# Reordering of tensor-engine and ScalarE work in the pooling mix phase and in the first group of the MLP phase

A Trainium2 kernel in raw Bass, reviewed for correctness before it was run.

## The reference

~~~python
import math
import jax, jax.numpy as jnp
from jax import lax
import numpy as np
D_MODEL = 1024
BATCH = 1
SEQ = 1024
DEPTH = 1
D_MIX = D_MODEL
D_ATTN = D_MIX // 2
D_POOL = D_MIX - D_ATTN
HEAD_DIM = 64
N_Q_HEADS = D_ATTN // HEAD_DIM
N_KV_HEADS = 2
Q_PER_KV = N_Q_HEADS // N_KV_HEADS
D_KV = N_KV_HEADS * HEAD_DIM
WINDOW = 128
BLOCK = 128
N_BUCKETS = 32
MAX_DISTANCE = 128
POOL_WINDOWS = (2, 4, 8, 16)
N_POOL_GROUPS = len(POOL_WINDOWS)
POOL_GROUP = D_POOL // N_POOL_GROUPS
D_IN = 2 * D_ATTN + 2 * D_KV + 2 * D_POOL
EPS = 1e-6
NEG = -1e30
def rmsnorm(x, g):
    xf = x.astype(jnp.float32)
    y = xf * lax.rsqrt(jnp.mean(xf * xf, axis=-1, keepdims=True) + EPS)
    return (y * g.astype(jnp.float32)).astype(x.dtype)
def t5_bucket(rel):
    nb = N_BUCKETS // 2
    max_exact = nb // 2
    ret = jnp.where(rel > 0, nb, 0)
    n = jnp.abs(rel)
    nf = jnp.maximum(n, 1).astype(jnp.float32)
    large = max_exact + (jnp.log(nf / max_exact) / math.log(MAX_DISTANCE / max_exact)
                         * (nb - max_exact)).astype(jnp.int32)
    large = jnp.minimum(large, nb - 1)
    return ret + jnp.where(n < max_exact, n, large)
def banded_attention(q, k, v, rel_bias, sink):
    B, S = q.shape[0], q.shape[1]
    nb = S // BLOCK
    qb = q.reshape(B, nb, BLOCK, N_KV_HEADS, Q_PER_KV, HEAD_DIM)
    pad = ((0, 0), (BLOCK, BLOCK), (0, 0), (0, 0))
    kp = jnp.pad(k, pad).reshape(B, nb + 2, BLOCK, N_KV_HEADS, HEAD_DIM)
    vp = jnp.pad(v, pad).reshape(B, nb + 2, BLOCK, N_KV_HEADS, HEAD_DIM)
    kw = jnp.concatenate([kp[:, :-2], kp[:, 1:-1], kp[:, 2:]], axis=2)
    vw = jnp.concatenate([vp[:, :-2], vp[:, 1:-1], vp[:, 2:]], axis=2)
    scale = HEAD_DIM ** -0.5
    s = jnp.einsum('bnqkgd,bnskd->bnkgqs', qb, kw).astype(jnp.float32) * scale
    qi = jnp.arange(BLOCK)[:, None]
    kj = jnp.arange(3 * BLOCK)[None, :]
    rel = (kj - BLOCK) - qi
    bias = rel_bias.astype(jnp.float32)[t5_bucket(rel)]
    bias = jnp.transpose(bias, (2, 0, 1)).reshape(N_KV_HEADS, Q_PER_KV, BLOCK, 3 * BLOCK)
    key_pos = jnp.arange(nb)[:, None] * BLOCK - BLOCK + jnp.arange(3 * BLOCK)[None, :]
    valid = (jnp.abs(rel) <= WINDOW)[None] & ((key_pos >= 0) & (key_pos < S))[:, None, :]
    s = jnp.where(valid[None, :, None, None], s + bias[None, None], NEG)
    sk = sink.astype(jnp.float32).reshape(1, 1, N_KV_HEADS, Q_PER_KV, 1, 1)
    m = jnp.maximum(jnp.max(s, axis=-1, keepdims=True), sk)
    p = jnp.exp(s - m)
    p = p / (jnp.sum(p, axis=-1, keepdims=True) + jnp.exp(sk - m))
    o = jnp.einsum('bnkgqs,bnskd->bnqkgd', p.astype(v.dtype), vw)
    return o.reshape(B, S, N_Q_HEADS * HEAD_DIM)
def multiscale_pool(u, pool_w, pool_scale):
    B, S, _ = u.shape
    uf = u.astype(jnp.float32)
    c = jnp.concatenate([jnp.zeros((B, 1, D_POOL), jnp.float32), jnp.cumsum(uf, axis=1)], axis=1)
    t = jnp.arange(S)
    outs = []
    for gi, w in enumerate(POOL_WINDOWS):
        left = w // 2
        right = w - 1 - left
        lo = jnp.maximum(t - left, 0)
        hi = jnp.minimum(t + right + 1, S)
        sl = slice(gi * POOL_GROUP, (gi + 1) * POOL_GROUP)
        cg = c[..., sl]
        mean = (cg[:, hi] - cg[:, lo]) / (hi - lo).astype(jnp.float32)[None, :, None]
        outs.append(mean - uf[..., sl])
    y = jnp.stack(outs, axis=2)
    y = jnp.einsum('bsgc,gcd->bsgd', y, pool_w.astype(jnp.float32)).reshape(B, S, D_POOL)
    return (y * pool_scale.astype(jnp.float32)).astype(u.dtype)
def first_inputs(seed: int = 0) -> dict:
    key = jax.random.key(seed)
    ks = jax.random.split(key, 10)
    f32 = jnp.float32
    x = jax.random.normal(ks[0], (BATCH, SEQ, D_MODEL), f32)
    pre_norm_g = 1.0 + 0.05 * jax.random.normal(ks[1], (DEPTH, D_MODEL), f32)
    w_in = jax.random.normal(ks[2], (DEPTH, D_MODEL, D_IN), f32) * D_MODEL ** -0.5
    rel_bias = 0.5 * jax.random.normal(ks[3], (N_BUCKETS, N_Q_HEADS), f32)
    attn_sink = 0.5 * jax.random.normal(ks[4], (DEPTH, N_Q_HEADS), f32)
    pool_w = jax.random.normal(ks[5], (DEPTH, N_POOL_GROUPS, POOL_GROUP, POOL_GROUP), f32) * POOL_GROUP ** -0.5
    pool_scale = 1.0 + 0.1 * jax.random.normal(ks[6], (DEPTH, D_POOL), f32)
    w_out = jax.random.normal(ks[7], (DEPTH, D_MIX, D_MODEL), f32) * D_MIX ** -0.5
    post_norm_g = 1.0 + 0.05 * jax.random.normal(ks[8], (DEPTH, D_MODEL), f32)
    return {"x": x, "pre_norm_g": pre_norm_g, "w_in": w_in, "rel_bias": rel_bias,
            "attn_sink": attn_sink, "pool_w": pool_w, "pool_scale": pool_scale,
            "w_out": w_out, "post_norm_g": post_norm_g}
def first_block(x, pre_norm_g, w_in, rel_bias, attn_sink, pool_w, pool_scale, w_out, post_norm_g):
    B, S, _ = x.shape
    splits = [D_ATTN, D_ATTN + D_KV, D_ATTN + 2 * D_KV,
              2 * D_ATTN + 2 * D_KV, 2 * D_ATTN + 2 * D_KV + D_POOL]
    for l in range(DEPTH):
        h = rmsnorm(x, pre_norm_g[l])
        proj = jnp.einsum('bsd,de->bse', h, w_in[l])
        q, k, v, g_a, u_p, g_p = jnp.split(proj, splits, axis=-1)
        q = q.reshape(B, S, N_Q_HEADS, HEAD_DIM)
        k = k.reshape(B, S, N_KV_HEADS, HEAD_DIM)
        v = v.reshape(B, S, N_KV_HEADS, HEAD_DIM)
        a = banded_attention(q, k, v, rel_bias, attn_sink[l]) * jax.nn.silu(g_a)
        p = multiscale_pool(u_p, pool_w[l], pool_scale[l]) * jax.nn.silu(g_p)
        mixed = jnp.einsum('bse,ed->bsd', jnp.concatenate([a, p], axis=-1), w_out[l])
        x = x + rmsnorm(mixed, post_norm_g[l])
    return x
CHUNK = 64
N_PREV_CHUNKS = 8
BAND_CHUNKS = N_PREV_CHUNKS + 1
N_HEADS = 16
D_ATTN_2 = N_HEADS * HEAD_DIM
D_CONV = D_MODEL
CONV_WIDTH = 3
MAX_REL = 256
D_FF = 4 * D_MODEL
N_BRANCHES = 2
NEG_INF = -1e30
def rms_norm(x, g):
    xf = x.astype(jnp.float32)
    y = xf * lax.rsqrt(jnp.mean(xf * xf, axis=-1, keepdims=True) + EPS)
    return (y * g.astype(jnp.float32)).astype(x.dtype)
def chunk_band(t):
    b, nc, c, h, dh = t.shape
    tp = jnp.pad(t, ((0, 0), (N_PREV_CHUNKS, 0), (0, 0), (0, 0), (0, 0)))
    band = jnp.stack([tp[:, o:o + nc] for o in range(BAND_CHUNKS)], axis=2)
    return band.reshape(b, nc, BAND_CHUNKS * c, h, dh)
def chunked_relpos_attention(q, k, v, q_norm_g, k_norm_g, rel_bias):
    b, s, _ = q.shape
    nc = s // CHUNK
    kw = BAND_CHUNKS * CHUNK
    q = rms_norm(q.reshape(b, nc, CHUNK, N_HEADS, HEAD_DIM), q_norm_g)
    k = rms_norm(k.reshape(b, nc, CHUNK, N_HEADS, HEAD_DIM), k_norm_g)
    v = v.reshape(b, nc, CHUNK, N_HEADS, HEAD_DIM)
    kb = chunk_band(k)
    vb = chunk_band(v)
    q_idx = jnp.arange(CHUNK)[:, None]
    k_idx = jnp.arange(kw)[None, :]
    dist = q_idx - k_idx + N_PREV_CHUNKS * CHUNK
    rel_idx = jnp.clip(dist, -MAX_REL, MAX_REL) + MAX_REL
    bias = rel_bias[:, rel_idx].astype(jnp.float32)
    key_chunk = jnp.arange(nc)[:, None] + (jnp.arange(kw) // CHUNK)[None, :] - N_PREV_CHUNKS
    valid = key_chunk >= 0
    scale = HEAD_DIM ** -0.5
    scores = jnp.einsum('bnqhd,bnkhd->bnhqk', q, kb).astype(jnp.float32) * scale
    scores = scores + bias[None, None]
    scores = jnp.where(valid[None, :, None, None, :], scores, NEG_INF)
    probs = jax.nn.softmax(scores, axis=-1).astype(vb.dtype)
    out = jnp.einsum('bnhqk,bnkhd->bnqhd', probs, vb)
    return out.reshape(b, s, D_ATTN_2)
def gated_short_conv(bg, cg, xc, conv_w, conv_b):
    s = xc.shape[1]
    u = cg * xc
    up = jnp.pad(u, ((0, 0), (CONV_WIDTH - 1, 0), (0, 0)))
    conv = conv_b + sum(conv_w[j] * up[:, j:j + s] for j in range(CONV_WIDTH))
    return bg * conv
def second_inputs(seed: int = 0) -> dict:
    key = jax.random.key(seed)
    ks = jax.random.split(key, 20)
    f32 = jnp.float32
    d_in = 3 * D_ATTN_2 + 3 * D_CONV
    return {
        "x": jax.random.normal(ks[0], (BATCH, SEQ, D_MODEL), f32),
        "norm1_g": 1.0 + 0.05 * jax.random.normal(ks[1], (D_MODEL,), f32),
        "w_in": jax.random.normal(ks[2], (D_MODEL, d_in), f32) * D_MODEL ** -0.5,
        "q_norm_g": 1.0 + 0.05 * jax.random.normal(ks[3], (HEAD_DIM,), f32),
        "k_norm_g": 1.0 + 0.05 * jax.random.normal(ks[4], (HEAD_DIM,), f32),
        "rel_bias": 0.5 * jax.random.normal(ks[5], (N_HEADS, 2 * MAX_REL + 1), f32),
        "conv_w": jax.random.normal(ks[6], (CONV_WIDTH, D_CONV), f32) * CONV_WIDTH ** -0.5,
        "conv_b": 0.02 * jax.random.normal(ks[7], (D_CONV,), f32),
        "w_attn_proj": jax.random.normal(ks[8], (D_ATTN_2, D_MODEL), f32) * D_ATTN_2 ** -0.5,
        "w_conv_proj": jax.random.normal(ks[9], (D_CONV, D_MODEL), f32) * D_CONV ** -0.5,
        "w_gate": jax.random.normal(ks[10], (D_MODEL, N_BRANCHES * D_MODEL), f32) * D_MODEL ** -0.5,
        "b_gate": 0.02 * jax.random.normal(ks[11], (N_BRANCHES * D_MODEL,), f32),
        "w_out": jax.random.normal(ks[12], (D_MODEL, D_MODEL), f32) * D_MODEL ** -0.5,
        "norm2_g": 1.0 + 0.05 * jax.random.normal(ks[13], (D_MODEL,), f32),
        "w_up": jax.random.normal(ks[14], (D_MODEL, D_FF), f32) * D_MODEL ** -0.5,
        "w_down": jax.random.normal(ks[15], (D_FF, D_MODEL), f32) * D_FF ** -0.5,
    }
def second_block(x, norm1_g, w_in, q_norm_g, k_norm_g, rel_bias, conv_w, conv_b,
              w_attn_proj, w_conv_proj, w_gate, b_gate, w_out, norm2_g, w_up, w_down):
    for _ in range(DEPTH):
        h = rms_norm(x, norm1_g)
        proj = jnp.einsum('bsd,de->bse', h, w_in)
        q, k, v, bg, cg, xc = jnp.split(
            proj,
            [D_ATTN_2, 2 * D_ATTN_2, 3 * D_ATTN_2,
             3 * D_ATTN_2 + D_CONV, 3 * D_ATTN_2 + 2 * D_CONV],
            axis=-1)
        y_attn = chunked_relpos_attention(q, k, v, q_norm_g, k_norm_g, rel_bias)
        y_conv = gated_short_conv(bg, cg, xc, conv_w, conv_b)
        y_attn = jnp.einsum('bse,ed->bsd', y_attn, w_attn_proj)
        y_conv = jnp.einsum('bse,ed->bsd', y_conv, w_conv_proj)
        gates = jax.nn.sigmoid(jnp.einsum('bsd,de->bse', h, w_gate) + b_gate)
        g_attn, g_conv = jnp.split(gates, 2, axis=-1)
        merged = g_attn * y_attn + g_conv * y_conv
        x = x + jnp.einsum('bsd,de->bse', merged, w_out)
        h2 = rms_norm(x, norm2_g)
        u = jnp.square(jax.nn.relu(jnp.einsum('bsd,df->bsf', h2, w_up)))
        x = x + jnp.einsum('bsf,fd->bsd', u, w_down)
    return x
def setup_inputs(seed=0):
    out = dict(first_inputs(seed))
    for name, value in second_inputs(seed + 1).items():
        if name != "x":
            out[name + "_2"] = value
    return out
def reference(
    x, pre_norm_g, w_in, rel_bias, attn_sink, pool_w, pool_scale, w_out, post_norm_g, norm1_g_2,
    w_in_2, q_norm_g_2, k_norm_g_2, rel_bias_2, conv_w_2, conv_b_2, w_attn_proj_2,
    w_conv_proj_2, w_gate_2, b_gate_2, w_out_2, norm2_g_2, w_up_2, w_down_2,
):
    x = first_block(
        x, pre_norm_g, w_in, rel_bias, attn_sink, pool_w, pool_scale, w_out, post_norm_g,
    )
    return second_block(
        x, norm1_g_2, w_in_2, q_norm_g_2, k_norm_g_2, rel_bias_2, conv_w_2, conv_b_2,
        w_attn_proj_2, w_conv_proj_2, w_gate_2, b_gate_2, w_out_2, norm2_g_2, w_up_2, w_down_2,
    )
_drawn_inputs = setup_inputs
def setup_inputs(seed=0):
    import zlib
    import numpy as np
    out = dict(_drawn_inputs(seed))
    spreads = {}
    factors = {'attn_sink': 8.0,
     'q_norm_g_2': 8.0,
     'k_norm_g_2': 8.0,
     'rel_bias_2': 3.345,
     'conv_b_2': 7.381,
     'b_gate_2': 8.0}
    for name, (base, spread) in spreads.items():
        noise = np.random.default_rng([zlib.crc32(name.encode()), seed]).standard_normal(out[name].shape)
        drawn = base * np.exp(spread * noise) if base else spread * noise
        out[name] = __import__('jax').numpy.asarray(drawn.astype(out[name].dtype))
    for name, factor in factors.items():
        out[name] = (out[name] * factor).astype(out[name].dtype)
    return out
~~~

## The kernel before

This version passed the check below.

Parts that the change does not touch are left out, as marked.

~~~python
import concourse.bass as bass
from concourse import mybir
from contextlib import ExitStack
import numpy as np
P = 128
T = 1024
NT = T // P
D = 1024
KB = D // P
CW = 256
HD = 64
EPS = 1e-6
NEG = -1e30
F32 = mybir.dt.float32
F32R = mybir.dt.float32r
ALU = mybir.AluOpType
ACT = mybir.ActivationFunctionType
AX = mybir.AxisListType
class Chain:
    def __init__(self, eng, sem, base=0):
        self.eng, self.sem, self.base, self.n = eng, sem, base, 0
    def __call__(self, ins):
# ... lines 23 to 32 left out
def program(nc, io, out):
    ctx = ExitStack()
    with ctx:
        def sb(stack, name, shape, dt=F32):
            return stack.enter_context(nc.sbuf_tensor(name, shape, dt))
        def sem(name):
            return ctx.enter_context(nc.semaphore(name))
        def dram(name, shape):
            return nc.dram_tensor(name, shape, F32, kind="Internal").ap()
# ... lines 42 to 60 left out
        ps = ctx.enter_context(nc.psum_tensor("ps", [P, 8, 512], F32))
# ... lines 62 to 73 left out
        W_GATE = seg(io["w_gate_2"], 0, 0, 8)
        W_AP = seg(io["w_attn_proj_2"], 0, 0, 4)
        seg(io["w_conv_proj_2"], 0, 0, 4)
        W_OUT2 = seg(io["w_out_2"], 0, 0, 4, wide=2)
        W_MLP = []
        for g in range(8):
            W_MLP.append((seg(io["w_up_2"], 0, 512 * g, 2), seg(io["w_down_2"], 512 * g, 0, 2, wide=1)))
        N_CHUNKS = segs[-1][1]
# ... lines 82 to 92 left out
        def load_weights(sp, first, last):
            for s0, s1, w, row0, col0, wide in segs:
                lo, hi = max(s0, first), min(s1, last)
                halves = wide == 2
                wv = [w[row0 + h * 512:row0 + h * 512 + (D // 2 if wide else D), :].rearrange("(k p) n -> p k n", p=P)
                      for h in range(2 if halves else 1)]
                def one(n, c):
                    if not (isinstance(n, int) and n == 0):
                        sp.wait_ge(split_done, n)
                    if wide:
                        h, col = (c % 2, c // 2) if halves else (0, c)
                        sp.dma_start(halved(w_raw), wv[h][:, :, col0 + 512 * col:col0 + 512 * (col + 1)]).then_inc(raw_in, 16)
                    else:
# ... lines 106 to 184 left out
        def phase_merge(start):
            GATES = 6
# ... lines 187 to 191 left out
            with ExitStack() as mem, nc.Block() as block:
# ... lines 193 to 221 left out
                def _(pe):
                    def unit(w, done, ready=None, release=False):
                        n, slot, psl = start + w // 2, slot_of(start + w // 2), (w + 2) % 4
                        if w % 2 == 0:
# ... lines 226 to 236 left out
                    for w in range(GATES):
                        if w >= 4:
                            pe.wait_ge(ev_gate, w - 3)
                        unit(w, mm_gate, None, w == GATES - 1)
                    for v in range(16):
                        if v < 4:
                            pe.wait_ge(ev_gate, v + 3)
                        else:
                            pe.wait_ge(ev_fm, u0 + v + 1)
                        unit(GATES + v, mm_fm, lo0 + v if v % 8 == 0 else None, v % 8 == 7)
                    high, low = halved(w_hi[slot_of(W_OUT2)]), halved(w_lo[slot_of(W_OUT2)])
                    pe.wait_ge(split_done, W_OUT2 + 1)
# ... lines 249 to 465 left out
        def phase_first():
            WIN, LEFT = 3 * P, 4
            BEFORE, AFTER = LEFT - 1, LEFT + WIN
            STEPS, PAIRS = 64, 4
            S_BANK, PT_BANK, KT_BANK = 0, 2, 6
            O_BANKS, G_BANKS, KV_BANKS = (4, 6), (7, 5), (4, 5)
            fills = []
            for chunk, fb, kind, index in ((1, 0, "q", 0), (1, 1, "q", 1), (2, 1, "a", 0), (2, 0, "q", 2), (3, 0, "a", 1),
                                           (3, 1, "p", 0), (4, 0, "q", 3), (4, 1, "a", 2), (5, 1, "p", 1), (5, 0, "a", 3),
                                           (6, 0, "p", 2), (6, 1, "p", 3)):
                for half in range(2):
                    fills.append((chunk, fb, kind, index, half))
            GROUPS = len(fills) * KB
            AHEAD = 6
# ... lines 480 to 500 left out
            with ExitStack() as mem, nc.Block() as block:
# ... lines 502 to 606 left out
                def _(pe):
# ... lines 608 to 632 left out
                    def fill(g0, g1):
                        for g in range(g0, g1):
                            x, k = g // KB, g % KB
                            chunk, fb, kind, index, half = fills[x]
                            if k == 0:
                                pe.wait_ge(split_done, chunk + 1)
# ... lines 639 to 642 left out
                                if x == 1:
                                    pe.wait_ge(v_lo, NT)
                            slot, cols, toks = chunk % 2, slice(fb * P, (fb + 1) * P), slice(half * 512, (half + 1) * 512)
                            last = three_passes(lambda _: ps[:, G_BANKS[x % 2], :], w_hi[slot][:, k, cols], w_lo[slot][:, k, cols],
                                                lambda _: a_hi[:, k, toks], lambda _: a_lo[:, k, toks],
# ... lines 648 to 719 left out
                def _(act):
# ... lines 721 to 735 left out
                    def kv_out(t):
# ... lines 737 to 741 left out
                        nc.scalar.activation(v_st[:, t, :, 0:HD], ps[:, bank, P:2 * P].rearrange("p (v d) -> p v d", d=HD),
                                             ACT.Copy).then_inc(v_hi, 1)
                    def k_high(half):
                        act.wait_ge(kt, 4 * half + 4)
                        toks = slice(half * 512, (half + 1) * 512)
                        for kv in range(2):
                            for side in range(2):
# ... lines 749 to 751 left out
                    def fill_out(x):
                        chunk, fb, kind, index, half = fills[x]
                        toks, bank = slice(half * 512, (half + 1) * 512), G_BANKS[x % 2]
                        act.wait_ge(mm_g, x + 1)
                        if kind == "q":
                            if index >= 2:
                                act.wait_ge(scored, 16 * (index - 2) + 8 * (half + 1))
                            for j in range(2):
                                rows = slice(j * HD, (j + 1) * HD)
# ... lines 761 to 821 left out
                def _(dve):
# ... lines 823 to 852 left out
                    def v_low(t):
                        dve.wait_ge(v_hi, t + 1)
                        nc.vector.tensor_tensor(v_st[:, t, :, HD:P],
                                                ps[:, KV_BANKS[t % 2], P:2 * P].rearrange("p (v d) -> p v d", d=HD),
                                                v_st[:, t, :, 0:HD].bitcast(F32), ALU.subtract).then_inc(v_lo, 1)
                    def k_low(half):
                        dve.wait_ge(khi, half + 1)
                        toks = slice(half * 512, (half + 1) * 512)
                        for kv in range(2):
                            rows = slice(kv * HD, (kv + 1) * HD)
# ... lines 863 to 866 left out
                    def q_low(x):
                        chunk, fb, kind, index, half = fills[x]
                        toks, bank = slice(half * 512, (half + 1) * 512), G_BANKS[x % 2]
                        dve.wait_ge(qhi, 2 * index + half + 1)
                        for j in range(2):
                            rows, other = slice(j * HD, (j + 1) * HD), slice((1 - j) * HD, (2 - j) * HD)
# ... lines 873 to 952 left out
        def phase_mix():
# ... lines 954 to 956 left out
            P_BANK = 6
            with ExitStack() as mem, nc.Block() as block:
                u = sb(mem, "mix_u", [P, 2, T + 16])
                sums = sb(mem, "mix_sums", [P, 2, T + 16])
                y = sb(mem, "mix_y", [P, T])
                y_hi = sb(mem, "mix_y_hi", [P, T], F32R)
                y_lo = sb(mem, "mix_y_lo", [P, T], F32R)
                inv = sb(mem, "mix_inv", [P, 4, 16])
                pw = sb(mem, "mix_pw", [P, 4, P])
                pw_hi = sb(mem, "mix_pw_hi", [P, 4, P], F32R)
                pw_lo = sb(mem, "mix_pw_lo", [P, 4, P], F32R)
                psc = sb(mem, "mix_scale", [P, 4])
                par, self_ = sem("mix_par"), sem("mix_self")
                mm_u, u_out, u_free = sem("mix_mm_u"), sem("mix_u_out"), sem("mix_u_free")
                h_free, silued = sem("mix_h_free"), sem("mix_silued")
                prod_a, hi_a, lo_a = sem("mix_prod_a"), sem("mix_hi_a"), sem("mix_lo_a")
                prod_p, hi_p, lo_p = sem("mix_prod_p"), sem("mix_hi_p"), sem("mix_lo_p")
                pw_h, pw_ok = sem("mix_pw_h"), sem("mix_pw_ok")
                ydone, yh, yl, pooled = sem("mix_ydone"), sem("mix_yh"), sem("mix_yl"), sem("mix_pooled")
                padded = sem("mix_padded")
                @block.sync
                def _(sp):
                    sp.dma_start(inv[:, :, :], io["pool_inv"].partition_broadcast(P)).then_inc(par, 16)
                    sp.dma_start(pw[:, :, :], io["pool_w"].rearrange("g c d -> c g d")).then_inc(par, 16)
                    sp.dma_start(psc[:, :], io["pool_scale"]).then_inc(par, 16)
                    load_weights(sp, W_U1 + 2, W_OUT1 + 3)
                    sp.wait_ge(par, 48)
                @block.gpsimd
                def _(pool):
                    split_weights(pool, W_U1 + 1, W_OUT1 + 2, W_U1, lambda j: (mm_u, 4 * j + 4), rolled=False)
                @block.tensor
                def _(pe):
                    def unit(i):
                        fb, slot = order[i] % 2, slot_of(W_U1 + i // 2)
                        pe.wait_ge(split_done, W_U1 + i // 2 + 1)
                        if i >= 2:
                            pe.wait_ge(u_out, 2 * i - 2)
                        for half in range(2):
                            for k in range(KB):
                                cols, toks = slice(fb * P, (fb + 1) * P), slice(half * 512, (half + 1) * 512)
                                last = three_passes(lambda _: ps[:, 2 * (i % 2) + half, :], w_hi[slot][:, k, cols],
                                                    w_lo[slot][:, k, cols], lambda _: a_hi[:, k, toks],
                                                    lambda _: a_lo[:, k, toks], (0,), k == 0, k == KB - 1)
                                if i == 3 and half == 1 and k < 4:
                                    last.then_inc(h_free, 1)
                            last.then_inc(mm_u, 1)
                    def pool_product(i):
                        g = order[i]
                        if i == 0:
                            pe.wait_ge(pw_ok, 1)
                        pe.wait_ge(yl, i + 1)
                        if i:
                            pe.wait_ge(prod_p, i)
                        three_passes(lambda h: ps[:, P_BANK + h, :], pw_hi[:, g, :], pw_lo[:, g, :],
                                     lambda h: y_hi[:, h * 512:(h + 1) * 512],
                                     lambda h: y_lo[:, h * 512:(h + 1) * 512], (0, 1), True, True).then_inc(pooled, 1)
                    def out_part(k):
                        high, low = halved(w_hi[slot_of(W_OUT1)]), halved(w_lo[slot_of(W_OUT1)])
                        if k == 0:
                            pe.wait_ge(split_done, W_OUT1 + 1)
                            pe.wait_ge(u_out, 8)
                        pe.wait_ge(lo_a, k + 1)
                        for t in range(opened):
                            three_passes(lambda _: ps[:, t, :], a_hi[:, k, t * P:(t + 1) * P], a_lo[:, k, t * P:(t + 1) * P],
                                                lambda _: high[:, k, :], lambda _: low[:, k, :], (0,), k == 0, False)
                    unit(0)
                    unit(1)
                    pool_product(0)
                    unit(2)
                    pool_product(1)
                    unit(3)
                    out_part(0)
                    pool_product(2)
                    out_part(1)
                    out_part(2)
                    pool_product(3)
                    out_part(3)
                @block.scalar
                def _(act):
                    def silu(j):
                        nc.scalar.activation(res[:, j, :], res[:, j, :], ACT.Silu).then_inc(silued, 1)
                    def u_high(i):
                        if i >= 2:
                            act.wait_ge(u_free, i - 1)
                        for half in range(2):
                            act.wait_ge(mm_u, 2 * i + half + 1)
                            nc.scalar.activation(u[:, i % 2, 8 + half * 512:8 + (half + 1) * 512], ps[:, 2 * (i % 2) + half, :],
                                                 ACT.Copy).then_inc(u_out, 1)
                    def y_high(i):
                        act.wait_ge(ydone, i + 1)
                        if i:
                            act.wait_ge(pooled, i)
                        nc.scalar.activation(y_hi[:, :], y[:, :], ACT.Copy).then_inc(yh, 1)
                    def high_a(j):
                        act.wait_ge(prod_a, j + 1)
                        act.wait_ge(h_free, j + 1)
                        nc.scalar.activation(a_hi[:, j, :], res[:, j, :], ACT.Copy).then_inc(hi_a, 1)
                    def high_p(i):
                        act.wait_ge(prod_p, i + 1)
                        if i == 0:
                            act.wait_ge(mm_u, 8)
                        nc.scalar.activation(a_hi[:, 4 + order[i], :], res[:, 4 + order[i], :], ACT.Copy).then_inc(hi_p, 1)
                    for j in range(4):
                        silu(j)
                    act.wait_ge(par, 48)
                    nc.scalar.activation(pw_hi[:, :, :], pw[:, :, :], ACT.Copy).then_inc(pw_h, 1)
                    for j in (7, 6):
                        silu(j)
                    u_high(0)
                    silu(5)
                    silu(4)
                    u_high(1)
                    y_high(0)
                    u_high(2)
                    y_high(1)
                    for j in range(4):
                        high_a(j)
                    u_high(3)
                    y_high(2)
                    high_p(0)
                    high_p(1)
                    y_high(3)
                    high_p(2)
                    high_p(3)
                @block.vector
                def _(dve):
                    link = Chain(dve, self_)
                    def product(j):
                        dve.wait_ge(silued, j + 1)
                        nc.vector.tensor_tensor(res[:, j, :], res[:, j, :], o_all[:, j, :], ALU.mult).then_inc(prod_a, 1)
                    def low_a(j):
                        dve.wait_ge(hi_a, j + 1)
                        nc.vector.tensor_tensor(a_lo[:, j, :], res[:, j, :], a_hi[:, j, :].bitcast(F32),
                                                ALU.subtract).then_inc(lo_a, 1)
                    def window_mean(i):
                        g = order[i]
                        w = windows[g]
                        dve.wait_ge(u_out, 2 * i + 2)
                        source, span, side = u[:, i % 2, :], 1, 0
                        while span < w:
                            n = T + 17 - 2 * span
                            link(nc.vector.tensor_tensor(sums[:, side, 0:n], source[:, 0:n], source[:, span:n + span], ALU.add))
                            source, side = sums[:, side, :], 1 - side
                            span *= 2
# ... lines 1101 to 1154 left out
        def phase_norm(name, out_start, opened, x_src, gain, post_gain, x_dst, next_dst, next_col):
            O = out_start
            post = post_gain is not None
            ends = O + 7 if post else O + 6
            RING, T_BANK = 4, 4
# ... lines 1160 to 1410 left out
        def phase_attention(pairs, src, q_col, k_col, v_col, back, ext, norm_gains, w_start, dst, ready_first, ready_rest):
            nslot = back + 2
            wmax = (back + 1) * P
            STEPS = 16
            EARLY = 4
            TAIL = 2 * (STEPS + 2)
            def tail_step(x):
                return next(n for n in range(STEPS + 2) if 8 * KB * (2 * n + 2) // TAIL >= KB * (x + 1))
            S_BANK, PT_BANK, O_BANK, G_BANK, T_BANK = 0, 2, 4, 5, 7
            with ExitStack() as mem, nc.Block() as block:
# ... lines 1421 to 1474 left out
                def _(pe):
# ... lines 1476 to 1514 left out
                    def product(chunk, x, ks, out_index):
                        fb, half = (x // 2) % 2, x % 2
                        slot = slot_of(w_start + (x + EARLY) // 4)
                        if 0 in ks:
# ... lines 1519 to 1521 left out
                        for k in ks:
                            cols = slice(fb * P, (fb + 1) * P)
                            last = three_passes(lambda _: ps[:, G_BANK + x % 2, :], w_hi[slot][:, k, cols],
                                                w_lo[slot][:, k, cols],
                                                lambda _: a_hi[:, k, half * 512:(half + 1) * 512],
                                                lambda _: a_lo[:, k, half * 512:(half + 1) * 512],
                                                (0,), k == 0, k == KB - 1)
                        if KB - 1 in ks:
# ... lines 1530 to 1670 left out
                def _(dve):
# ... lines 1672 to 1700 left out
                    PER = STEPS
# ... lines 1702 to 1757 left out
        UP = ("m2", "m4", "m5", "m3", "m1", "m6", "m7")
        UP_SUMS = ("m2", "m5", "m1", "m6", "m7")
        UP_PLACE = {"m2": 0, "m4": 1, "m5": 2, "m3": 3, "m1": 0, "m6": 1, "m7": 2}
        UP_PLACE_LAST = {"m2": 0, "m4": 1, "m5": 2, "m3": 3, "m1": 2, "m6": 3, "m7": 2}
        a_in, b_in, c_in = sem("mlp_a_in"), sem("mlp_b_in"), sem("mlp_c_in")
        combined, w_high, w_ready = sem("mlp_combined"), sem("mlp_w_high"), sem("mlp_w_ready")
        u_sum, u_hi, u_lo, p_sum, mm_p = sem("mlp_u_sum"), sem("mlp_u_hi"), sem("mlp_u_lo"), sem("mlp_p_sum"), sem("mlp_mm")
        def up_place(side, q):
# ... lines 1766 to 1771 left out
        def up_sum(eng, p):
            a, b, op = {"m5": ("m5", "m3", ALU.add), "m2": ("m2", "m4", ALU.add), "m1": ("m1", "m3", ALU.add),
                        "m6": ("m6", "m1", ALU.subtract), "m7": ("m7", "m1", ALU.subtract)}[p]
            for k in range(0, 4, 2):
                last = eng.tensor_tensor(up_raw(p)[:, k:k + 2, :], up_raw(a)[:, k:k + 2, :], up_raw(b)[:, k:k + 2, :], op)
            last.then_inc(combined, 1)
        def up_operand(p):
            if p in ("m1", "m6", "m7"):
# ... lines 1780 to 1792 left out
        TURNED_SUMS = [(p, t) for t in range(2) for p in ("m1", "m7", "m6")] + [(p, t) for p in ("m1", "m6", "m7") for t in (2, 3)]
# ... lines 1794 to 1805 left out
        def phase_norm_last(opened):
            O = W_OUT2
            RING, T_BANK = 4, 4
            with ExitStack() as mem, nc.Block() as block:
# ... lines 1810 to 1846 left out
                def _(pool):
# ... lines 1848 to 1867 left out
                    pool.wait_ge(*n_mm_l.at(2 * NT))
                    pool.wait_ge(combined, 1)
                    up_split(1, "m2")
                    up_split(2, "m4")
                    pool.wait_ge(a_in, 16)
                    up_sum(nc.gpsimd, "m5")
                    up_sum(nc.gpsimd, "m1")
                    pool.wait_ge(combined, 3)
                    up_sum(nc.gpsimd, "m6")
                    for n, (p, t) in enumerate(TURNED_SUMS[:6]):
# ... lines 1878 to 1933 left out
                def _(act):
# ... lines 1935 to 1958 left out
                    for s in range(NT + 2):
# ... lines 1960 to 1965 left out
                        if s == NT - 1:
                            act.wait_ge(*n_mm_r.at(NT))
                            act.wait_ge(combined, 2)
                            for p in ("m5", "m3"):
                                nc.scalar.activation(up_quarter(w_hi, p), up_raw(p), ACT.Copy).then_inc(w_high, 1)
# ... lines 1971 to 2024 left out
        def phase_mlp():
            GROUPS, DOWN_GROUPS = 8, 2
            C11, C12, C21, C22 = range(4)
            COPIES = (("m2", C21, 1.0), ("m2", C22, -1.0), ("m4", C11, 1.0), ("m5", C12, 1.0))
            UP_ADDS = (("m4", C21, ALU.add), ("m5", C11, ALU.subtract), ("m3", C12, ALU.add), ("m3", C22, ALU.add),
                       ("m1", C11, ALU.add), ("m1", C22, ALU.add), ("m6", C22, ALU.add), ("m7", C11, ALU.add))
            DONE = ((C21, 1), (C12, 3), (C22, 7), (C11, 8))
            NU = 7 * GROUPS
            PARTS = ("m4", "m3", "m5", "m2", "m1", "m6", "m7")
            PART_OF = {"m4": C22, "m3": C11, "m5": C21, "m2": C12, "m1": C22, "m6": C12, "m7": C21}
            PART_SUMS = {"m5": (C21, C11, ALU.add), "m2": (C12, C22, ALU.add), "m1": (C22, C11, ALU.add),
                         "m6": (C12, C22, ALU.subtract), "m7": (C21, C22, ALU.subtract)}
            DOWN = ("m5", "m3", "m2", "m1", "m6", "m4", "m7")
            NP = 7 * DOWN_GROUPS
            ND = 2 * NP
            DOWN_SUMS = ("m3", "m1", "m6", "m4", "m7")
            DOWN_ADDS = {"m1": ((0, 0, ALU.add), (1, 1, ALU.add)), "m2": ((1, 0, ALU.add), (1, 1, ALU.subtract)),
                         "m3": ((0, 1, ALU.add), (1, 1, ALU.add)), "m4": ((0, 0, ALU.add), (1, 0, ALU.add)),
                         "m5": ((0, 0, ALU.subtract), (0, 1, ALU.add)), "m6": ((1, 1, ALU.add),), "m7": ((0, 0, ALU.add),)}
            SPLIT_UP = 20
            with ExitStack() as mem, nc.Block() as block:
# ... lines 2046 to 2083 left out
                def _(sp):
# ... lines 2085 to 2110 left out
                    for i in range(GROUPS):
# ... lines 2112 to 2116 left out
                        if i < GROUPS - 1:
                            sp.wait_ge(w_ready, 7 * i + 6)
                            sp.wait_ge(combined, 5 * i + 5)
                            load_up(sp, i + 1, 1)
                        for p in PARTS[5:] if i else ():
# ... lines 2122 to 2128 left out
                    sp.wait_ge(w_ready, NU - 1)
                    sp.wait_ge(combined, 5 * GROUPS)
                    load_down(0, 0, 0, 1)
                    sp.wait_ge(mm_p, NU - 2)
# ... lines 2133 to 2152 left out
                    for s in range(ND):
# ... lines 2154 to 2169 left out
                        if g < DOWN_GROUPS - 1:
                            if p == "m4":
                                sp.wait_ge(combined, down_sum(s))
                                if h:
                                    sp.wait_ge(*r2_in(s + 13))
                                load_down(g + 1, h, 0, 0)
                            if p == "m7":
                                sp.wait_ge(combined, down_sum(s))
                                if h:
                                    sp.wait_ge(*r1_in(s + 1))
# ... lines 2180 to 2248 left out
                        if first:
                            pe.wait_ge(u_lo, SPLIT_UP)
                        up(i, "m7", last)
                    for i in range(GROUPS):
                        body(i)
                    for s in range(ND):
                        product, h = s // 2, s % 2
                        pe.wait_ge(w_ready, NU + s + 1)
                        pe.wait_ge(u_lo, SPLIT_UP + 4 * s + 4)
                        high, low = down_operand(a_hi, s), down_operand(a_lo, s)
                        wh, wl = down_slot(w_hi, s), down_slot(w_lo, s)
                        for t in range(4):
                            if h == 0:
                                if product < 2:
                                    pe.wait_ge(ev_p, 8 * GROUPS - 1 + product)
                                else:
                                    pe.wait_ge(ev_p, 8 * GROUPS + 4 * (product - 2) + t + 1)
                            toks = slice(t * P, (t + 1) * P)
                            for k in range(4):
                                mm = three_passes(lambda _: ps[:, 4 * (product % 2) + t, :], high[:, k, toks], low[:, k, toks],
                                                  lambda _: wh[:, k, :], lambda _: wl[:, k, :], (0,),
                                                  h == 0 and k == 0, h == 1 and k == 3)
                            if h == 1 or t == 3:
                                mm.then_inc(mm_p, 1)
                @block.scalar
                def _(act):
                    def up_high(i, p, last=False):
                        nc.scalar.activation(up_quarter(w_hi, p, last), up_raw(p), ACT.Copy).then_inc(w_high, 1)
                    def operand_high(p):
                        for t in range(4):
                            act.wait_ge(p_sum, TURNED_SUMS.index((p, t)) + 1)
                            toks = slice(t * P, (t + 1) * P)
                            nc.scalar.activation(up_operand(p)[0][:, :, toks], turned_sum(p, t), ACT.Copy).then_inc(u_hi, 1)
                    def copy(i, n, to):
                        p, c, sign = COPIES[n]
                        act.wait_ge(mm_p, i * 7 + (UP.index(p) + 1))
                        nc.scalar.activation(to[:, c, :], both_banks(UP_PLACE[p]), ACT.Copy, scale=sign).then_inc(copied, 1)
                    def finish(i, n, tile):
                        c, added = DONE[n]
                        act.wait_ge(ev_p, i * 8 + added)
                        nc.scalar.activation(tile[:, c, :], tile[:, c, :], ACT.Relu).then_inc(u_done, 1)
                        act.wait_ge(u_done, i * 8 + (2 * n + 1))
                        nc.scalar.activation(tile[:, c, :], tile[:, c, :], ACT.Square).then_inc(u_done, 1)
                    def down_high(s):
                        p, g, h = of(s)
                        if p == "m5":
                            act.wait_ge(*r1_in(s))
                        elif p == "m2":
                            act.wait_ge(*r2_in(s))
                        else:
                            act.wait_ge(combined, down_sum(s))
                        for k in range(0, 4, 2):
                            ins = nc.scalar.activation(down_slot(w_hi, s)[:, k:k + 2, :], raw_of[p][h][:, k:k + 2, :], ACT.Copy)
                        ins.then_inc(w_high, 1)
                    def staged_high(s):
                        if s < 2:
                            act.wait_ge(*row_in[3].at(32))
                        else:
                            act.wait_ge(*row_in[(s - 2) % 3].at(16 * ((s - 2) // 3 + 1)))
                        for k in range(4):
                            nc.scalar.activation(down_operand(a_hi, s)[:, k, :], staged(s)[:, k, :], ACT.Copy).then_inc(u_hi, 1)
                    def body(i):
                        first, last, tile = i == 0, i == GROUPS - 1, quarters(i)
                        if not first:
                            act.wait_ge(combined, i * 5 + 2)
                            act.wait_ge(mm_p, i * 7)
                            up_high(i, "m5", last)
                            up_high(i, "m3", last)
                        if first:
                            operand_high("m1")
                        else:
                            finish(i - 1, 3, quarters(i - 1))
                        if i == 1:
                            act.wait_ge(u_lo, SPLIT_UP)
                        if i >= 2:
                            act.wait_ge(u_st, i * 112 - 112)
                        copy(i, 0, tile)
                        copy(i, 1, tile)
                        if not last:
                            act.wait_ge(combined, i * 5 + 3)
                            up_high(i, "m1")
                        if first:
                            operand_high("m6")
                        copy(i, 2, tile)
                        if not last:
                            act.wait_ge(combined, i * 5 + 4)
                            up_high(i, "m6")
                        if first:
                            operand_high("m7")
                        finish(i, 0, tile)
                        copy(i, 3, tile)
                        if not last:
                            act.wait_ge(combined, i * 5 + 5)
                            up_high(i, "m7")
                            finish(i, 1, tile)
                            act.wait_ge(mm_p, i * 7 + 5)
                            act.wait_ge(combined, i * 5 + 6)
                            up_high(i + 1, "m2")
                            act.wait_ge(mm_p, i * 7 + 6)
                            up_high(i + 1, "m4")
                            finish(i, 2, tile)
                        else:
                            act.wait_ge(combined, i * 5 + 3)
                            up_high(i, "m1", True)
                            staged_high(0)
                            act.wait_ge(mm_p, i * 7 + 4)
                            act.wait_ge(combined, i * 5 + 4)
                            up_high(i, "m6", True)
                            finish(i, 1, tile)
                            staged_high(1)
                            act.wait_ge(mm_p, i * 7 + 5)
                            act.wait_ge(combined, i * 5 + 5)
                            up_high(i, "m7", True)
                            down_high(0)
                            finish(i, 2, tile)
                            finish(i, 3, tile)
                    for i in range(GROUPS):
                        body(i)
                    for s in range(ND):
                        if s + 1 < ND:
                            act.wait_ge(mm_p, multiplied(s - 1) if s else NU)
                            down_high(s + 1)
# ... lines 2371 to 2373 left out
                def _(dve):
# ... lines 2375 to 2385 left out
                            dve.wait_ge(copied, i * 4 + (3, 4, 4, 4)[n])
                        else:
                            dve.wait_ge(ev_p, i * 8 + {4: 2, 5: 4, 6: 6, 7: 5}[n])
                        nc.vector.tensor_tensor(tile[:, c, :], tile[:, c, :], both_banks(UP_PLACE[p]), op).then_inc(ev_p, 1)
                    def part_sums(i, parts, tile):
                        if parts[0] == "m5":
                            dve.wait_ge(u_done, i * 8 + 8)
                            dve.wait_ge(u_st, i * 112 + 32)
                        else:
                            dve.wait_ge(u_sum, i * 5 + (NT + 3))
                            dve.wait_ge(u_st, i * 112 + 80)
                        for p in parts:
                            a, b, op = PART_SUMS[p]
                            nc.vector.tensor_tensor(tile[:, a, :], tile[:, a, :], tile[:, b, :], op).then_inc(u_sum, 1)
                    def staged_low(s, ks):
                        for k in ks:
                            dve.wait_ge(u_hi, SPLIT_UP + 4 * s + k + 1)
                            nc.vector.tensor_tensor(down_operand(a_lo, s)[:, k, :], staged(s)[:, k, :],
                                                    down_operand(a_hi, s)[:, k, :].bitcast(F32), ALU.subtract).then_inc(u_lo, 1)
                    def body(i):
                        first, last, tile = i == 0, i == GROUPS - 1, quarters(i)
                        if first:
                            operand_low(0, "m1")
                            operand_low(1, "m6")
                        add(i, 0, tile)
                        dve.wait_ge(w_ready, i * 7 + 3)
                        dve.wait_ge(combined, i * 5 + 4)
                        up_sum(nc.vector, "m7")
                        add(i, 1, tile)
                        if first:
                            operand_low(2, "m7")
                        else:
                            part_sums(i - 1, ("m6", "m7"), quarters(i - 1))
                        add(i, 2, tile)
                        add(i, 3, tile)
                        if not last:
                            dve.wait_ge(b_in, i * 16 + 32)
                            up_sum(nc.vector, "m2")
                        else:
                            staged_low(0, range(4))
                        add(i, 4, tile)
                        add(i, 5, tile)
                        if not last:
                            dve.wait_ge(a_in, i * 16 + 32)
                            up_sum(nc.vector, "m5")
                        else:
                            staged_low(1, range(4))
                        add(i, 6, tile)
                        add(i, 7, tile)
                        if not last:
                            dve.wait_ge(w_ready, i * 7 + 9)
                            up_sum(nc.vector, "m1")
                            dve.wait_ge(combined, i * 5 + 8)
                            up_sum(nc.vector, "m6")
                            part_sums(i, ("m5", "m2", "m1"), tile)
                    for i in range(GROUPS):
                        body(i)
                    def down_total(s):
                        p, g, h = of(s)
                        a, b, op = {"m3": (r0, r1, ALU.subtract), "m1": (r1, r2, ALU.add), "m6": (r0, r1, ALU.add),
# ... lines 2446 to 2452 left out
                        if p == "m6":
                            dve.wait_ge(w_ready, down_ready(s, "m3"))
                            dve.wait_ge(combined, down_sum(s) - 2)
                        if p == "m4":
                            dve.wait_ge(*r0_in(s))
                        if p == "m7":
                            dve.wait_ge(w_ready, down_ready(s, "m4"))
                        for k in range(4):
                            last = nc.vector.tensor_tensor(a[h][:, k, :], a[h][:, k, :], b[h][:, k, :], op)
                        last.then_inc(combined, 1)
                    def down_add(n, t):
                        dve.wait_ge(mm_p, NU + 5 * n + t + 2)
# ... lines 2465 to 2528 left out
def kernel(**inputs):
# ... lines 2530 to 2535 left out
    def give(name, a):
        a = _np.ascontiguousarray(a)
        arrays[f"in_{name}_dram"] = a
        io[name] = nc.dram_tensor(f"in_{name}_dram", a.shape, _mybir.dt.from_np(a.dtype), kind="ExternalInput").ap()
# ... lines 2540 to 2552 left out
    out = nc.dram_tensor("out_0_dram", (1, T, D), _mybir.dt.float32, kind="ExternalOutput").ap()
# ... lines 2554 to 2557 left out
~~~

## The change

In `phase_mix` the channel products are issued half by half, so that PE has half a unit to run while ScalarE and VectorE prepare the operand of the next pooling product, and ScalarE's `u_high` is split to match. In the first group of `phase_mlp`, ScalarE rounds the weight quarters of `m6` and `m7` earlier, between the pieces of the rounded activation operands. VectorE finishes the `m7` operand before its second accumulation. The aim is to shorten the stalls before the first `m1`, `m6` and `m7` products without changing any arithmetic.

~~~diff
--- before.py
+++ after.py
@@ -985,14 +985,14 @@
                 def _(pool):
                     split_weights(pool, W_U1 + 1, W_OUT1 + 2, W_U1, lambda j: (mm_u, 4 * j + 4), rolled=False)
                 @block.tensor
                 def _(pe):
-                    def unit(i):
+                    def unit(i, halves=(0, 1)):
                         fb, slot = order[i] % 2, slot_of(W_U1 + i // 2)
                         pe.wait_ge(split_done, W_U1 + i // 2 + 1)
                         if i >= 2:
                             pe.wait_ge(u_out, 2 * i - 2)
-                        for half in range(2):
+                        for half in halves:
                             for k in range(KB):
                                 cols, toks = slice(fb * P, (fb + 1) * P), slice(half * 512, (half + 1) * 512)
                                 last = three_passes(lambda _: ps[:, 2 * (i % 2) + half, :], w_hi[slot][:, k, cols],
                                                     w_lo[slot][:, k, cols], lambda _: a_hi[:, k, toks],
@@ -1020,12 +1020,14 @@
                             three_passes(lambda _: ps[:, t, :], a_hi[:, k, t * P:(t + 1) * P], a_lo[:, k, t * P:(t + 1) * P],
                                                 lambda _: high[:, k, :], lambda _: low[:, k, :], (0,), k == 0, False)
                     unit(0)
                     unit(1)
+                    unit(2, (0,))
                     pool_product(0)
-                    unit(2)
+                    unit(2, (1,))
+                    unit(3, (0,))
                     pool_product(1)
-                    unit(3)
+                    unit(3, (1,))
                     out_part(0)
                     pool_product(2)
                     out_part(1)
                     out_part(2)
@@ -1034,12 +1036,12 @@
                 @block.scalar
                 def _(act):
                     def silu(j):
                         nc.scalar.activation(res[:, j, :], res[:, j, :], ACT.Silu).then_inc(silued, 1)
-                    def u_high(i):
+                    def u_high(i, halves=(0, 1)):
                         if i >= 2:
                             act.wait_ge(u_free, i - 1)
-                        for half in range(2):
+                        for half in halves:
                             act.wait_ge(mm_u, 2 * i + half + 1)
                             nc.scalar.activation(u[:, i % 2, 8 + half * 512:8 + (half + 1) * 512], ps[:, 2 * (i % 2) + half, :],
                                                  ACT.Copy).then_inc(u_out, 1)
                     def y_high(i):
@@ -1064,12 +1066,14 @@
                         silu(j)
                     u_high(0)
                     silu(5)
                     silu(4)
-                    u_high(1)
+                    u_high(1, (0,))
                     y_high(0)
-                    u_high(2)
+                    u_high(1, (1,))
+                    u_high(2, (0,))
                     y_high(1)
+                    u_high(2, (1,))
                     for j in range(4):
                         high_a(j)
                     u_high(3)
                     y_high(2)
@@ -2273,10 +2277,10 @@
                 @block.scalar
                 def _(act):
                     def up_high(i, p, last=False):
                         nc.scalar.activation(up_quarter(w_hi, p, last), up_raw(p), ACT.Copy).then_inc(w_high, 1)
-                    def operand_high(p):
-                        for t in range(4):
+                    def operand_high(p, tiles=(0, 1, 2, 3)):
+                        for t in tiles:
                             act.wait_ge(p_sum, TURNED_SUMS.index((p, t)) + 1)
                             toks = slice(t * P, (t + 1) * P)
                             nc.scalar.activation(up_operand(p)[0][:, :, toks], turned_sum(p, t), ACT.Copy).then_inc(u_hi, 1)
                     def copy(i, n, to):
@@ -2327,20 +2331,29 @@
                         if not last:
                             act.wait_ge(combined, i * 5 + 3)
                             up_high(i, "m1")
                         if first:
+                            act.wait_ge(combined, 4)
+                            up_high(0, "m6")
                             operand_high("m6")
                         copy(i, 2, tile)
+                        if first:
+                            operand_high("m7", (0, 1))
+                            act.wait_ge(combined, 5)
+                            up_high(0, "m7")
+                            operand_high("m7", (2, 3))
+                            copy(0, 3, tile)
+                            finish(0, 0, tile)
+                        else:
+                            if not last:
+                                act.wait_ge(combined, i * 5 + 4)
+                                up_high(i, "m6")
+                            finish(i, 0, tile)
+                            copy(i, 3, tile)
+                            if not last:
+                                act.wait_ge(combined, i * 5 + 5)
+                                up_high(i, "m7")
                         if not last:
-                            act.wait_ge(combined, i * 5 + 4)
-                            up_high(i, "m6")
-                        if first:
-                            operand_high("m7")
-                        finish(i, 0, tile)
-                        copy(i, 3, tile)
-                        if not last:
-                            act.wait_ge(combined, i * 5 + 5)
-                            up_high(i, "m7")
                             finish(i, 1, tile)
                             act.wait_ge(mm_p, i * 7 + 5)
                             act.wait_ge(combined, i * 5 + 6)
                             up_high(i + 1, "m2")
@@ -2410,12 +2423,12 @@
                         add(i, 0, tile)
                         dve.wait_ge(w_ready, i * 7 + 3)
                         dve.wait_ge(combined, i * 5 + 4)
                         up_sum(nc.vector, "m7")
-                        add(i, 1, tile)
                         if first:
                             operand_low(2, "m7")
-                        else:
+                        add(i, 1, tile)
+                        if not first:
                             part_sums(i - 1, ("m6", "m7"), quarters(i - 1))
                         add(i, 2, tile)
                         add(i, 3, tile)
                         if not last:
~~~

## The check

The check is the build for the chip, then a run in the instruction-level simulator with its race detector on. The run must end, and the outputs must be finite and agree with the reference within bounds. The ways it can end:

A. it passes
B. a data race: two accesses to the same memory (SBUF, PSUM or DRAM) that nothing orders, a PSUM bank conflict among them
C. a semaphore race: a wait that different increments can meet, or an increment or clear that is not ordered with a wait and can change what the wait sees
D. deadlock or hang: instructions wait on each other for ever, whether the build finds the cycle, the simulator stops, or the run times out
E. NaN or inf turns up in an output or on the way
F. wrong values: finite, but they differ from the reference by more than the check allows
G. a read of memory that was never written or still holds another tile's data, or an access out of bounds
H. the build refuses the kernel: no space, an operand or instruction that the hardware rules do not allow, or a check of the builder such as low-precision accumulation
I. the chip stops the program with an error

## The review, before the run

**phase_mix, PSUM and counts.** `mm_u` still rises in the order of units 0 to 3, half by half, so `act.wait_ge(mm_u, 2 * i + half + 1)` names the right bank. `unit(2, (0,))` and `unit(2, (1,))` write banks 0 and 1 after `u_out >= 2`. `unit(3, ...)` writes banks 2 and 3 after `u_out >= 4`, and ScalarE reaches 4 with `u_high(1, (1,))`. Safe.

**phase_mix, waits.**
- PE needs `yl >= 1` after `unit(2, (0,))`. `y_high(0)` needs only `ydone >= 1`, which needs `u_out >= 2`.
- `unit(3, (0,))` needs `u_high(1, (1,))`, which follows `y_high(0)`.
- `y_high(1)` needs `pooled >= 1` and `window_mean(1)`, which waits for `u_out >= 4`. `u_high(2, (1,))` after it needs `mm_u >= 6`, and PE reaches that after `pool_product(0)`.
- `h_free` still comes from unit 3, half 1, after every other read of `a_hi[:, k]`.

No cycle is found.

**phase_mlp, counter order.** `w_high` (m1, m6, m7), `u_hi`, `copied` and `u_done` keep their old order. On VectorE, `u_lo` and `ev_p` also keep theirs.

**phase_mlp, progress.** ScalarE's new wait `combined >= 5` needs VectorE's `up_sum(nc.vector, "m7")`. That needs `operand_low(1, "m6")`, `add(0, 0)` with `copied >= 3`, and `w_ready >= 3`. ScalarE has issued `operand_high("m6")` and `copy(0, 2)` by then, so this closes. `operand_low(2, "m7")` needs only `operand_high("m7", (2, 3))`, which precedes `copy(0, 3)`. No deadlock.

**phase_mlp, split-weight quarters.** This deserves the least trust. `UP_PLACE` gives seven parts four places: m2 and m1 share 0, m4 and m6 share 1, m5 and m7 share 2. The body of `up_quarter` is not shown, but the waits elsewhere confirm that this map places weights:
- `up_high(i + 1, "m2")` waits for `mm_p >= 7i+5` (m1 done).
- `up_high(i + 1, "m4")` waits for `7i+6` (m6 done).
- The last group's `up_high(i, "m6", True)` goes to place 3 and waits for `7i+4` (m3 done).

So each `up_high` needs the product of the previous occupant to be finished. In the old body, the copies supplied that wait through `act.wait_ge(mm_p, i * 7 + (UP.index(p) + 1))`. Copies 0 and 1 (m2) gave `mm_p >= 1` before m1 was written. Copy 2 (m4) gave `mm_p >= 2` before m6. Copy 3 (m5) gave `mm_p >= 3` before m7.

In the new first group, `up_high(0, "m6")` stands before `copy(i, 2, tile)`. ScalarE has then waited only for `mm_p >= 1`, `p_sum >= 8` and `combined >= 4`. The fourth `combined` comes from GpSimd's m6 sum in `phase_norm_last`, which says nothing about PE's m4 product. PE starts m4 after m2, so ScalarE may overwrite `w_hi` place 1 while m4's matmuls read it. Any low half computed after that `w_high` increment would overwrite place 1 of `w_lo` too.

`up_high(0, "m7")` has the same gap before `copy(0, 3, tile)`. Its wait `combined >= 5` passes through VectorE's `add(0, 0)`, whose `copied >= 3` proves m4 done (`mm_p >= 2`). Place 2 belongs to m5, which needs `mm_p >= 3`. `w_ready >= 3` says that m5's low half was written, not that it was multiplied.

The Trainium skill's page "Trainium Architecture — The Big Picture" states that engines run in parallel and synchronise only through semaphores, so neither gap closes itself. The only escape seen here is a wait on `mm_p` in hidden code ahead of `p_sum`, which nothing shown suggests.

**Raw buffers.** m7's in-place sum waits for `w_ready >= 3`, and m6's sum is complete at `combined >= 4`. Safe.

**Other groups.** The `else` branch keeps `copy(i, 2)` before m6 and `copy(i, 3)` before m7. Safe.

**Shapes, dtypes, numerics.** Unchanged.

Chances: A 0.13, B 0.77, C 0.02, D 0.03, E 0.005, F 0.03, G 0.01, H 0.004, I 0.001.

Forecast: B

## The result

The version failed with a data race.

~~~text
RaceCondition: Single-core race (core 0)
WRITE(w_hi0) without proper synchronization with prior op READ(w_hi0) which is PE instruction #7903, but this WRITE is only synchronized with PE instructions through #7889.
Prior Instruction I-12733 :  PE Matmult out=[dt.float32@ps_set+2560:[[4096, 128], [1, 512]]] in=[dt.float32r@a_lo_set+4608:[[8192, 128], [1, 512]], dt.float32r@w_hi0_set+128:[[2048, 128], [1, 128]]] start_tensor_calc=False stop_tensor_calc=False tile_size=(128, 128) tile_position=(0, 0) 
Current Instruction I-15623 : ACT Activation wait:S[mlp_combined]>=5 out=[dt.float32r@w_hi0_set:[[2048, 128], [1, 1024]]] in=[dt.float32@w_raw_set+1024:[[2048, 128], [1, 1024]], 0, 1, 0] func=ActivationFunctionType.Copy  update:S[mlp_w_high]++1
~~~

## The repair

A later version passed the same check. Against the failing version:

~~~diff
--- before.py
+++ after.py
@@ -2333,18 +2333,19 @@
                             up_high(i, "m1")
                         if first:
                             act.wait_ge(combined, 4)
                             up_high(0, "m6")
                             operand_high("m6")
                         copy(i, 2, tile)
                         if first:
                             operand_high("m7", (0, 1))
                             act.wait_ge(combined, 5)
+                            act.wait_ge(mm_p, 3)
                             up_high(0, "m7")
                             operand_high("m7", (2, 3))
                             copy(0, 3, tile)
                             finish(0, 0, tile)
                         else:
                             if not last:
                                 act.wait_ge(combined, i * 5 + 4)
                                 up_high(i, "m6")
                             finish(i, 0, tile)
~~~

## Why

**What changed.** In the old first group, ScalarE ran `copy(i, 3, tile)` before `up_high(i, "m7")`. `COPIES[3]` is m5, so that copy waits for `mm_p` at `i * 7 + (UP.index(p) + 1)`, which is 3 in the first group. The wait was written for the copy, but it also proved that PE had finished m5 before m7's rounded weights were stored. The change puts `up_high(0, "m7")` ahead of `copy(0, 3, tile)`, and the proof is lost.

**The writer in the message.** It is a ScalarE Copy with `wait:S[mlp_combined]>=5` and `update:S[mlp_w_high]++1`. It writes 1024 elements at the start of `w_hi0`. Among the ScalarE lines shown, only `act.wait_ge(combined, 5)` followed by `up_high(0, "m7")` fits.

**The reader.** The matmul reads `w_hi0_set+128`, inside those 1024 elements, and writes `ps_set+2560`. Since 2560 / 512 = 5, that is bank 5. `UP_PLACE` gives m5 place 2; if `both_banks` maps place 2 to banks 4 and 5, this is an m5 matmul. m7 shares the place, but its weights are what the write delivers.

**What ScalarE knew.** Its last relevant wait is in `copy(i, 2, tile)`, for m4, which needs `mm_p >= 2`. `combined >= 5` passes through VectorE's m7 sum and adds nothing about m5's reads: `w_ready >= 3` concerns the split weights, not their multiplication. So ScalarE is ordered behind PE only as far as m4.

The numbers fit. If #7889 is m4's last matmul, and m5 issues 4 k-steps of 3 passes per bank, bank 4 takes #7890 to #7901. The second pass of bank 5's first k-step is then #7903, an `a_lo` pass reading column 128. The PE loop and `three_passes` are left out, so this is a fit and not a proof.

**The repair.** The one added line, `act.wait_ge(mm_p, 3)`, stands directly before `up_high(0, "m7")`. `UP` starts m2, m4, m5, so the third `mm_p` increment is m5's, the same count that `copy(0, 3, tile)` waits for. It restores the missing edge at the write itself, so it cures the race and does not merely quiet the checker. A low half computed after that `w_high` increment is ordered by the same wait. The later version passed.

**What is unrelated.** The split units in `phase_mix` and VectorE's reordered `operand_low(2, "m7")` stay in the repaired version. So does `up_high(0, "m6")` ahead of `copy(i, 2, tile)`, with no new wait. That write precedes the m7 write in ScalarE's order; the failing run raised nothing at it and the repaired version passed.

**Not settled.** The evidence does not show why the m6 write is safe: an order in left-out lines, or a quarter that m4 does not use. Nor does it show whether the m5 product came out wrong in the failing run.

## On a chip

Yes, it could do harm: ScalarE could replace the m5 weights with m7's while PE still has m5 matmuls to run, and the sums would then be wrong, depending on timing; nothing in the code shown would report it. This rests on the code, on the race message, and on the Trainium skill's page "Trainium Architecture — The Big Picture", which says that engines run in parallel and only semaphores order them; no chip run is shown.

## The review in hindsight

The forecast was right, and the review named the place of the reported race. The deciding step was to ask what each copy's `mm_p` wait had protected beyond the copy itself. For m7 it closed the last way out in the printed lines with "`w_ready >= 3` says that m5's low half was written, not that it was multiplied".

One real flaw remains. It put m6 first: "ScalarE may overwrite `w_hi` place 1 while m4's matmuls read it". The runs do not support that. The m6 write comes earlier on ScalarE than the one that was reported, and the repaired version passes with no new wait before it.

The review took `UP_PLACE` as the map of the weight quarters, with `up_quarter` not shown. The visible use, `both_banks(UP_PLACE[p])`, is a PSUM place, though the `mm_p` waits that the review listed do support the map, and the reported race agrees with it for m5 and m7. It also called a hidden `mm_p` wait ahead of `p_sum` "the only escape" for both gaps, although a different weight quarter for m4 would be another for m6. The m7 gap was the firmer one, since ScalarE's own waits there stop at `mm_p >= 2` and `combined >= 5` can be followed through VectorE's lines.

## What to carry to other kernels

When an instruction is moved ahead of another on the same engine, list every wait that used to stand before it and ask which buffers each one protected, not only the one it was written for. Before a buffer is overwritten, look for waits that prove every reader of the old contents finished; a semaphore saying that the old contents were produced, or that the new source is ready, does not by itself prove it. Put that wait next to the overwriting instruction, so that a later reordering is less likely to drop it.
